# A change to a kernel

A Trainium2 kernel in raw Bass. Each change is traced through the code before it is run; then its result is given, and at the end why.

## The inputs

From the reference program:

~~~python
D_MODEL = 1024
BATCH = 1
SEQ = 512
DEPTH = 2
DEC_BATCH = 8
DEC_SEQ = 8
PAST_LEN = 1024
PAGE_SIZE = 128
HEAD_DIM = 64
SWA_WIDTH = D_MODEL // 2
N_Q_HEADS = SWA_WIDTH // HEAD_DIM
N_KV_HEADS = 2
Q_PER_KV = N_Q_HEADS // N_KV_HEADS
KV_WIDTH = N_KV_HEADS * HEAD_DIM
WINDOW = 128
ROPE_THETA = 500000.0
ROT_DIM = HEAD_DIM // 4
POOL_WINDOWS = (2, 4, 8, 16)
N_POOL_GROUPS = 4
POOL_WIDTH = D_MODEL // 4
POOL_GROUP = POOL_WIDTH // N_POOL_GROUPS
POOL_STATE = max(POOL_WINDOWS) - 1
N_MEM = 256
N_X_HEADS = 4
X_WIDTH = N_X_HEADS * HEAD_DIM
N_BRANCH = 3
IN_COLS = POOL_WIDTH + SWA_WIDTH + 2 * KV_WIDTH + X_WIDTH + N_BRANCH * D_MODEL
SPLITS = (POOL_WIDTH,
          POOL_WIDTH + SWA_WIDTH,
          POOL_WIDTH + SWA_WIDTH + KV_WIDTH,
          POOL_WIDTH + SWA_WIDTH + 2 * KV_WIDTH,
          POOL_WIDTH + SWA_WIDTH + 2 * KV_WIDTH + X_WIDTH)
D_FF = 256 * math.ceil(8 * D_MODEL / 3 / 256)
ALPHA = (2 * DEPTH) ** 0.25
BETA = (8 * DEPTH) ** -0.25
~~~

The reference program's inputs, by name, type and shape:

~~~text
x_prompt: float32 [1, 512, 1024]
x_sample: float32 [8, 8, 1024]
cache_swa_k: float32 [2, 8, 128, 2, 64]
cache_swa_v: float32 [2, 8, 128, 2, 64]
state_pool: float32 [2, 8, 15, 256]
cache_mem_k: float32 [2, 8, 256, 4, 64]
cache_mem_v: float32 [2, 8, 256, 4, 64]
mem_prompt: float32 [1, 256, 1024]
w_mem_k: float32 [2, 1024, 256]
w_mem_v: float32 [2, 1024, 256]
ffn1_w_gate: float32 [2, 1024, 2816]
ffn1_w_up: float32 [2, 1024, 2816]
ffn1_w_down: float32 [2, 2816, 1024]
ln1_g: float32 [2, 1024]
ln1_b: float32 [2, 1024]
w_in: float32 [2, 1024, 4352]
pool_mix: float32 [2, 4, 64, 64]
pool_scale: float32 [2, 256]
attn_sink: float32 [2, 8]
w_br_pool: float32 [2, 256, 1024]
w_br_swa: float32 [2, 512, 1024]
w_br_cross: float32 [2, 256, 1024]
w_o: float32 [2, 1024, 1024]
ln2_g: float32 [2, 1024]
ln2_b: float32 [2, 1024]
ffn2_w_gate: float32 [2, 1024, 2816]
ffn2_w_up: float32 [2, 1024, 2816]
ffn2_w_down: float32 [2, 2816, 1024]
ln3_g: float32 [2, 1024]
ln3_b: float32 [2, 1024]
~~~

## The kernel

This version passes the check below. Parts that the changes do not touch are left out, as marked.

~~~python
from contextlib import ExitStack
import concourse.bass as bass
from concourse import mybir
F32 = mybir.dt.float32
F32R = mybir.dt.float32r
ALU = mybir.AluOpType
ACT = mybir.ActivationFunctionType
AX = mybir.AxisListType
L = 2
P = 128
D = 1024
KC = D // P
T_PROMPT = 512
DEC_B, DEC_T = 8, 8
T = T_PROMPT + DEC_B * DEC_T
TH = T // 2
D_FF = 2816
FC = D_FF // P
HD = 64
WIN = 128
N_MEM = 256
N_BLK = T_PROMPT // WIN
POOL_STATE = 15
N_GATE_EARLY = 12
# ... lines 25 to 31 stand in the diff
Q_DOWN = {0: 22, 1: 81}
Q_IN = 34
Q_GATES = 39
# ... lines 35 to 40 stand in the diff
U_IN = 26
U_GATES = 31
U_MERGE = 37
U_WO = 47
USES = 77
GROUPS = [("swa_sample",), ("cross_sample",)]
for _n in range(N_BLK):
    GROUPS += [("swa", _n, 0), ("swa", _n, 1), ("cross", _n)]
# ... lines 49 to 60 left out
S_USE = {k: i for i, k in enumerate(S_ORDER)}
T_USE = {k: i for i, k in enumerate(T_ORDER)}
NS, NT = len(S_ORDER), len(T_ORDER)
C_COS, C_SIN, C_ID, C_ROT, C_ONES = 0, T, 2 * T, 2 * T + P, 2 * T + 2 * P
# ... lines 65 to 74 left out
TMP = XP_P + DEC_B * XP_S
def build(nc, wblk, x0, mem0, cst_d, par_d, mks_d, mvs_d, kcs_d, vcs_d, sps_d,
          y_out, kT_out, v_out, poolp_out, pools_out, mk_out, mv_out, kc_out, vc_out):
    with ExitStack() as ctx:
        def sb(name, shape, dt=F32):
            return ctx.enter_context(nc.sbuf_tensor(name, [P] + shape, dt))
        def sem(name):
            return ctx.enter_context(nc.semaphore(name))
        x = sb("x", [KC, T])
        xh, xl = sb("xh", [KC, T], F32R), sb("xl", [KC, T], F32R)
# ... lines 85 to 88 left out
        tmp = sb("tmp", [4, TMP])
# ... lines 90 to 93 left out
        region_bytes = 2 * FC * T * 4
# ... lines 95 to 129 left out
        pair = [ctx.enter_context(nc.psum_tensor(f"pair{i}", [P, 2, 512], F32)) for i in range(2)]
        S = ctx.enter_context(nc.psum_tensor("S", [P, 2, 512], F32))
# ... lines 132 to 134 left out
        ones = cst[:, C_ONES:C_ONES + P]
        def halves(t):
            return t[:, :, 0:TH]
# ... lines 138 to 145 left out
        blk_done = sem("blk_done")
        pair_free = [sem("pair_free0"), sem("pair_free1")]
        s_free, t_free = sem("s_free"), sem("t_free")
        x_hi = sem("x_hi")
        x_lo, x_lo_p = sem("x_lo"), sem("x_lo_p")
        x_full = sem("x_full")
        mem_hi, mem_ready = sem("mem_hi"), sem("mem_ready")
        h_hi, h_split = sem("h_hi"), sem("h_split")
        half_done = sem("half_done")
        sum_ready, mean_done, cent = sem("sum_ready"), sem("mean_done"), sem("cent")
        sq_ready, sq_used, std_ready, normed = sem("sq_ready"), sem("sq_used"), sem("std_ready"), sem("normed")
# ... lines 157 to 161 left out
        merge_sum, merge_hi, merge_ready = sem("merge_sum"), sem("merge_hi"), sem("merge_ready")
        small_set = sem("small_set")
        block = ctx.enter_context(nc.Block())
        def pq(l, off):
            return l * PAIRS + (PAIR_MEM + off)
        def n_use(l, off):
            return l * USES + (U_MEM + off)
# ... lines 169 to 172 left out
        def x_hi_count(l, n, h, c):
            return l * (3 * 2 * KC) + (n * 2 * KC + h * KC + c + 1)
        def norm_count(l, n, h, c):
            return l * (3 * 2 * KC) + (n * 2 * KC + h * KC + c + 1)
        def x_split(l, n, h, c):
            if c in BY_POOL:
                m = len(BY_POOL)
                return x_lo_p, l * (6 * m) + (n * 2 * m + h * m + BY_POOL.index(c) + 1)
# ... lines 181 to 196 stand in the diff
                    return t[:, :, 0:384].rearrange("p a (b k) -> p a b k", b=2)
                return t[:, 0:768].rearrange("p (a b k) -> p a b k", a=2, b=2)
            if kind == "cross_sample":
                if t is S:
                    return t[:, 0:1, :].rearrange("p a (b k) -> p a b k", b=2)
                return t[:, 0:512].rearrange("p (a b k) -> p a b k", a=1, b=2)
            if t is S:
                return t[:, :, :].rearrange("p a (b k) -> p a b k", b=2)
# ... lines 205 to 225 left out
        def _(sp):
# ... lines 227 to 231 left out
            def load_blocks(qq):
                for s in range(2):
                    b = sp.snap(qq * 2 + s)
                    src = wblk[bass.ds(b, 1), :, :].rearrange("o p n -> p (o n)")
                    sp.wait_ge(w_lo, b - 1)
                    sp.dma_start(raw[:, s, :], src).then_inc(raw_in[s], 16)
            with sp.Fori(1, PAIR_MEM + 1) as i:
                load_blocks(i)
            sp.wait_ge(pair_free[1], U_MEM + 1)
            sp.wait_ge(pair_free[0], U_MEM + 1)
# ... lines 242 to 248 left out
            with sp.Fori(0, L) as l:
# ... lines 250 to 253 left out
                src = lay(par_d)
                sp.wait_ge(x_full, x_full_count(l, 0))
                sp.dma_start(par[:, :], src).then_inc(par_in, 16)
# ... lines 257 to 259 left out
                sp.wait_ge(blk_done, pq(l, Q_IN) * 2)
# ... lines 261 to 265 left out
                with nc.allow_non_contiguous_dma(reason="15 columns per sequence"):
                    for c in range(2):
                        src = sps_d[bass.ds(l, 1), :, c, :, :].rearrange("o p b t -> p (o b) t")
                        sp.dma_start(xps[:, c, :, 0:POOL_STATE], src).then_inc(state_in, 16)
                with sp.Fori(35, 40) as i:
                    load_blocks(pq(l, 0) + i)
                src = lay(mvs_d)
                sp.wait_ge(scores_done, l * NG + 2)
                sp.dma_start(mcs[:, :, :].rearrange("p c k -> p (c k)"), src).then_inc(values_in, 16)
# ... lines 275 to 283 left out
                sp.wait_ge(pair_free[1], n_use(l, U_IN + 2) + 2)
                sp.dma_start(dvp, v[:, 3, :]).then_inc(stored, 16)
                sp.dma_start(dvs, v[0:64, 4, :]).then_inc(stored, 16)
                sp.wait_ge(pair_free[0], n_use(l, U_IN + 4) + 2)
                sp.wait_ge(pair_free[1], n_use(l, U_IN + 4) + 2)
# ... lines 289 to 295 left out
            sp.wait_ge(x_full, x_full_count(L, 0))
# ... lines 297 to 300 left out
        def _(act):
            act.sem_inc(pair_free[0], 1)
            act.sem_inc(pair_free[1], 1)
            act.sem_inc(s_free, 1)
            act.sem_inc(t_free, 1)
            act.sem_inc(x_full, 1)
            def round_w(qq, s, first=False):
                act.wait_ge(raw_in[s], (qq + 1) * 16)
                if not first:
                    act.wait_ge(blk_done, qq * 2 + s - 1)
                nc.scalar.activation(wh[:, s, :], raw[:, s, :], ACT.Copy).then_inc(w_hi, 1)
# ... lines 312 to 314 left out
            for s in range(2):
                round_w(0, s, first=True)
            act.wait_ge(x_in, 16)
            for h in range(2):
                for c in range(KC):
                    nc.scalar.activation(xh[:, c, half(h)], x[:, c, half(h)], ACT.Copy).then_inc(x_hi, 1)
            with act.Fori(0, L) as l:
                for what in range(2):
                    for s in range(2):
                        b = l * 4 + (2 * what + s)
                        act.wait_ge(blk_done, b + 1)
                        dst = mtmp[:, bass.ds(l, 1), :].rearrange("p o n -> p (o n)")
                        src = pair[s][:, 0, 0:N_MEM]
                        if what == 0:
                            nc.scalar.activation(dst[:, s * N_MEM:(s + 1) * N_MEM], src, ACT.Copy).then_inc(pair_free[s], 1)
                        else:
                            nc.scalar.activation(
                                dst[:, 2 * N_MEM:].rearrange("p (j f) -> p j f", j=2)[:, :, s * P:(s + 1) * P],
                                src.rearrange("p (j f) -> p j f", j=2), ACT.Copy).then_inc(pair_free[s], 1)
                        round_w(l * 2 + (what + 1), s)
            def prime(function):
                nc.scalar.activation(small[:, 60:61], small[:, 61:62], function)
            def ffn(l, f):
                prime(ACT.Silu)
                with act.Fori(0, FC) as j:
                    qq = pq(l, Q_GU[f]) + j
                    u = n_use(l, U_GU[f]) + j
                    act.wait_ge(blk_done, qq * 2 + 1)
                    act.wait_ge(pair_free[1], u + 1)
                    nc.scalar.activation(two(tmp[:, 0, 0:T]), halves(pair[0]), ACT.Silu).then_inc(pair_free[0], 1)
                    round_w(qq + 1, 0)
                    round_w(qq + 1, 1)
                    act.wait_ge(pair_free[1], u + 2)
                    nc.scalar.activation(Hh[:, bass.ds(j * T, T)], tmp[:, 1, 0:T], ACT.Copy).then_inc(h_hi, 1)
                with act.Fori(0, 11) as i:
                    for s in range(2):
                        round_w(pq(l, Q_DOWN[f]) + i + 1, s)
            def layer_norm(l, n, nxt):
                prime(ACT.Sqrt)
# ... lines 354 to 364 stand in the diff
                                         bias=eps[:, 0:1]).then_inc((std_ready, s_free)[h], 1)
                for h in range(2):
# ... lines 367 to 373 stand in the diff
                layer_norm(l, 0, pq(l, Q_IN))
                prime(ACT.Exp)
                def in_blk(off, s):
                    act.wait_ge(blk_done, pq(l, Q_IN + off) * 2 + s + 1)
                for i in range(5):
                    in_blk(i // 2, i % 2)
                    if i >= 2:
                        act.wait_ge(rope_done, l * 5 + i - 1)
                    nc.scalar.activation(two(tmp[:, i % 2, 0:T]), halves(pair[i % 2]), ACT.Copy,
                                         scale=HD ** -0.5 if i < 4 else 1.0).then_inc(pair_free[i % 2], 1)
                    round_w(pq(l, Q_IN + 1 + i // 2), i % 2)
                in_blk(2, 1)
                nc.scalar.activation(v[:, 0:4, :], pair[1][:, 0, :].rearrange("p (s c) -> p s c", s=4), ACT.Copy)
                nc.scalar.activation(v[0:64, 4, :], pair[1][0:64, 1, 0:P], ACT.Copy).then_inc(pair_free[1], 1)
                round_w(pq(l, Q_IN + 3), 1)
                for c in range(2):
                    in_blk(3, c)
                    nc.scalar.activation(two(xq[:, c, :]), halves(pair[c]), ACT.Copy, scale=HD ** -0.5).then_inc(pair_free[c], 1)
                    round_w(pq(l, Q_IN + 4), c)
                def softmax_exp(i):
# ... lines 394 to 396 left out
                    src = score_view(S if kind in ("cross", "cross_sample") else prob, kind)
                    dst = score_view(prob, kind)
                    na = 1 if kind == "cross_sample" else 2
                    for j in range(2 * na):
                        last = nc.scalar.activation(dst[:, j // 2, j % 2, f:], src[:, j // 2, j % 2, f:], ACT.Exp,
                                                    bias=small[:, j:j + 1], accum_out=small[:, 8 + j:9 + j])
                    if kind in ("cross", "cross_sample"):
                        last.then_inc(s_free, 1)
                        act.drain().then_inc(exp_done, 1)
# ... lines 406 to 419 left out
                def out_hi(i):
                    act.wait_ge(pv_done, l * NG + i + 1)
                    for dst, src in out_parts(i):
                        last = nc.scalar.activation(dst(yh), src, ACT.Copy)
                    last.then_inc(y_hi, 1)
                def pool_hi(c):
                    act.wait_ge(mix_done, l * 2 + c + 1)
                    nc.scalar.activation(two(yh[:, c, :]), halves(S), ACT.Copy, scale=par[:, P_SCALE + c:P_SCALE + c + 1]).then_inc(y_hi, 1)
                for i in range(NG):
# ... lines 429 to 435 left out
                    if i < 2:
                        in_blk(4, i)
                        nc.scalar.activation(xpp[:, i, POOL_STATE:POOL_STATE + TH], pair[i][:, 0, 0:TH], ACT.Copy)
                        nc.scalar.activation(xpp[:, i, POOL_STATE + TH:XP_P], pair[i][:, 1, 0:T_PROMPT - TH], ACT.Copy)
                        nc.scalar.activation(xps[:, i, :, POOL_STATE:XP_S],
                                             pair[i][:, 1, T_PROMPT - TH:TH].rearrange("p (b t) -> p b t", b=8),
                                             ACT.Copy).then_inc(pair_free[i], 1)
                        round_w(pq(l, Q_GATES), i)
                    else:
                        gi = i - 2
                        act.wait_ge(blk_done, pq(l, Q_GATES) * 2 + gi + 1)
                        nc.scalar.activation(two(gates[:, gi * T:(gi + 1) * T]), halves(pair[gi % 2]), ACT.Tanh,
                                             scale=0.5).then_inc(pair_free[gi % 2], 1)
                        round_w(pq(l, Q_GATES + 1 + gi // 2), gi % 2)
                copy_pt(NG - 1)
# ... lines 451 to 462 stand in the diff
                        else:
                            round_w(qq + 1, n % 2)
                            act.wait_ge(merge_sum, l * 8 + i * 4 + merge_order(mm) + 1)
                            m = i * 2 + mm
                            nc.scalar.activation(mgh[:, bass.ds(m * T, T)], tmp[:, merge_order(mm) % 2, 0:T],
                                                 ACT.Copy).then_inc(merge_hi, 1)
                with act.Fori(0, 3) as i:
                    for s in range(2):
                        round_w(pq(l, Q_WO) + i + 1, s)
# ... lines 472 to 475 left out
        def _(dve):
            def rest_w(qq, s):
                dve.wait_ge(w_hi, qq * 2 + s + 1)
                nc.vector.tensor_tensor(wl[:, s, :], raw[:, s, :], wh[:, s, :].bitcast(F32), ALU.subtract).then_inc(w_lo, 1)
# ... lines 480 to 483 left out
            nc.vector.tensor_tensor(meml[:, :, :], mem[:, :, :], memh[:, :, :].bitcast(F32), ALU.subtract).then_inc(mem_ready, 1)
            for s in range(2):
                rest_w(0, s)
            for h in range(2):
                for c in BY_DVE:
                    dve.wait_ge(x_hi, x_hi_count(0, 0, h, c))
                    nc.vector.tensor_tensor(xl[:, c, half(h)], x[:, c, half(h)], xh[:, c, half(h)].bitcast(F32),
                                            ALU.subtract).then_inc(x_lo, 1)
            with dve.Fori(1, PAIR_MEM + 1) as i:
                for s in range(2):
                    rest_w(i, s)
            def add_residual(m, s, x_whole):
                xm = x[:, bass.ds(m, 1), :].rearrange("p o t -> p (o t)")
                dve.wait_ge(x_full, x_whole)
                nc.vector.scalar_tensor_tensor(out=two(xm), in0=two(xm), scalar=ALPHA, in1=halves(pair[s]),
                                               op0=ALU.mult, op1=ALU.add).then_inc(pair_free[s], 1)
                dve.drain()
                nc.vector.tensor_tensor(tmp[:, 2, 0:T], tmp[:, 2, 0:T], xm, ALU.add)
                dve.drain()
            def ffn(l, f):
                with dve.Fori(0, FC) as j:
                    qq = pq(l, Q_GU[f]) + j
                    u = n_use(l, U_GU[f]) + j
                    rest_w(qq + 1, 0)
                    dve.drain()
                    dve.wait_ge(blk_done, qq * 2 + 2)
                    dve.wait_ge(pair_free[0], u + 2)
                    nc.vector.scalar_tensor_tensor(out=two(tmp[:, 1, 0:T]), in0=two(tmp[:, 0, 0:T]), scalar=0.5,
                                                   in1=halves(pair[1]), op0=ALU.mult, op1=ALU.mult).then_inc(pair_free[1], 1)
                    rest_w(qq + 1, 1)
                    dve.wait_ge(h_hi, l * (2 * FC) + (f * FC + 1) + j)
                    hj = bass.ds(j * T, T)
                    nc.vector.tensor_tensor(Hl[:, hj], tmp[:, 1, 0:T], Hh[:, hj].bitcast(F32), ALU.subtract).then_inc(h_split, 1)
                nc.vector.memset(tmp[:, 2, 0:T], 0.0)
                dve.drain()
                def down(i, steps):
                    for n in steps:
                        qq = pq(l, Q_DOWN[f] + n // 2) + i * 3
                        rest_w(qq + 1, n % 2)
                        if n % 3 == 2:
                            dve.wait_ge(blk_done, qq * 2 + n % 2 + 1)
# ... lines 525 to 528 left out
            def layer_norm(l, n, nxt, tail):
                def residual(h):
                    for m, s in tail:
# ... lines 532 to 534 left out
                        if h == 1:
                            last.then_inc(pair_free[s], 1)
                        dve.drain()
                        nc.vector.tensor_tensor(tmp[:, 2, half(h)], tmp[:, 2, half(h)], xm, ALU.add)
                    dve.drain().then_inc(sum_ready, 1)
                def center(h):
                    dve.wait_ge(mean_done, l * 6 + (2 * n + h + 1))
                    for c in range(KC):
                        nc.vector.tensor_tensor(x[:, c, half(h)], x[:, c, half(h)], TP[:, h, 0:TH], ALU.subtract).then_inc(cent, 1)
                def scale(h):
                    nc.vector.reciprocal(tmp[:, 3, half(h)], tmp[:, 3, half(h)])
                    dve.drain()
                    for c in range(KC + 1):
                        if c < KC:
                            g = par[:, P_LN + 16 * n + c:P_LN + 16 * n + c + 1]
                            xc = x[:, c, half(h)]
                            nc.vector.scalar_tensor_tensor(out=xc, in0=xc, scalar=g, in1=tmp[:, 3, half(h)],
                                                           op0=ALU.mult, op1=ALU.mult).then_inc(normed, 1)
                        if c - 1 in BY_DVE:
                            b = par[:, P_LN + 16 * n + 8 + c - 1:P_LN + 16 * n + 8 + c]
                            dve.wait_ge(x_hi, x_hi_count(l, n + 1, h, c - 1))
                            nc.vector.scalar_tensor_tensor(out=xl[:, c - 1, half(h)], in0=x[:, c - 1, half(h)], scalar=b,
                                                           in1=xh[:, c - 1, half(h)].bitcast(F32), op0=ALU.add,
                                                           op1=ALU.subtract).then_inc(x_lo, 1)
# ... lines 559 to 562 left out
                dve.wait_ge(blk_done, nxt * 2)
                residual(1)
                center(1)
                dve.drain().then_inc(t_free, 1)
# ... lines 567 to 571 left out
            with dve.Fori(0, L) as l:
# ... lines 573 to 580 left out
                def rope(i):
                    dst = q[:, i, :] if i < 4 else k[:, :]
                    dve.drain()
                    dve.wait_ge(rot_done, l * 5 + i + 1)
                    nc.vector.tensor_tensor(dst, tmp[:, i % 2, 0:T], cst[:, C_COS:C_COS + T], ALU.mult)
                    nc.vector.tensor_tensor(two(prob[:, 0:T]), two(cst[:, C_SIN:C_SIN + T]), halves(S), ALU.mult).then_inc(s_free, 1)
                    dve.drain()
                    nc.vector.tensor_tensor(dst, dst, prob[:, 0:T], ALU.add).then_inc(rope_done, 1)
# ... lines 589 to 602 left out
                for c in range(2):
                    dve.wait_ge(pair_free[c], n_use(l, U_IN + 3) + 2)
# ... lines 605 to 609 left out
                def softmax_max(i):
# ... lines 611 to 619 left out
                    elif kind == "swa_sample":
                        for a in range(2):
# ... lines 622 to 624 left out
                            last = nc.vector.tensor_tensor(p4[:, a, :, P:192], s4[:, a, :, P:192], m, ALU.add)
                        last.then_inc(s_free, 1)
                    masked = kind in ("swa", "swa_sample")
                    if masked:
                        dve.drain()
                    src = p4 if masked else s4
                    nj = 2 if kind == "cross_sample" else 4
                    last = nc.vector.tensor_reduce(small[:, 0:nj].rearrange("p (a b) -> p a b", b=2), src[:, :, :, f:],
                                                   AX.X, ALU.max, negate=True)
                    if masked:
                        dve.drain()
                        if kind == "swa":
                            kv = GROUPS[i][2]
                            nc.vector.tensor_tensor(small[:, 0:4], small[:, 0:4], small[:, 32 + 4 * kv:36 + 4 * kv], ALU.min)
                            dve.drain()
                            last = nc.vector.tensor_tensor(small[:, 4:8], small[:, 0:4],
                                                           par[:, P_SINK + 4 * kv:P_SINK + 4 * kv + 4], ALU.add)
                        else:
                            nc.vector.tensor_scalar(small[:, 0:4], small[:, 0:4], small[:, 40:41], None, ALU.min)
                            dve.drain()
                            last = nc.vector.tensor_scalar(small[:, 4:8], small[:, 0:4], par[:, P_SROW:P_SROW + 1], None, ALU.add)
                    last.then_inc(max_ready, 1)
                def softmax_div(i):
# ... lines 648 to 651 left out
                    if kind in ("swa", "swa_sample"):
                        nc.vector.tensor_tensor(small[:, 8:12], small[:, 8:12], small[:, 16:20], ALU.add)
                        dve.drain()
                    nc.vector.reciprocal(small[:, 20:20 + nj], small[:, 8:8 + nj])
                    dve.drain()
# ... lines 657 to 663 left out
                def out_lo(i):
                    dve.wait_ge(y_hi, y_before(i) + 1)
                    for dst, src in out_parts(i):
                        last = nc.vector.tensor_tensor(dst(yl), src, dst(yh).bitcast(F32), ALU.subtract)
                    last.then_inc(t_free, 1)
                def pool_lo(c):
                    dve.wait_ge(y_hi, l * (NG + 2) + 4 + 2 * c + 1)
                    nc.vector.scalar_tensor_tensor(out=two(yl[:, c, :]), in0=halves(S), scalar=par[:, P_SCALE + c:P_SCALE + c + 1],
                                                   in1=two(yh[:, c, :]).bitcast(F32), op0=ALU.mult, op1=ALU.subtract).then_inc(s_free, 1)
                for i in range(NG):
                    if i in (5, 6):
                        pool_lo(i - 5)
                    softmax_max(i)
                    softmax_div(i)
                    if i > 0:
                        out_lo(i - 1)
# ... lines 680 to 686 stand in the diff
                            o = merge_order(mm)
                            m = i * 2 + mm
                            gslot = (i * 2 + mm % 4) * 3
# ... lines 690 to 697 stand in the diff
                                ins = nc.vector.scalar_tensor_tensor(out=two(out), in0=two(g), scalar=1.0, in1=halves(ps),
                                                                     op0=ALU.add, op1=ALU.mult)
                                ins.then_inc((s_free, t_free, pair_free[n % 2])[b], 1)
                                if b:
                                    dve.drain()
                                    ins = nc.vector.tensor_tensor(acc, acc, tmp[:, 3, 0:T], ALU.add)
                                    if b == 2:
                                        ins.then_inc(merge_sum, 1)
                                    else:
                                        dve.drain()
                            dve.wait_ge(merge_hi, l * 8 + i * 4 + o + 1)
                            mt = bass.ds(m * T, T)
                            nc.vector.tensor_tensor(mgl[:, mt], acc, mgh[:, mt].bitcast(F32), ALU.subtract).then_inc(merge_ready, 1)
                nc.vector.memset(tmp[:, 2, 0:T], 0.0)
                dve.drain()
                with dve.Fori(0, 3) as i:
                    for s in range(2):
                        qq = pq(l, Q_WO) + i
                        rest_w(qq + 1, s)
                        dve.wait_ge(blk_done, qq * 2 + s + 1)
                        add_residual(i * 2 + s, s, x_full_count(l, 1))
                layer_norm(l, 1, pq(l, Q_GU[1]), [(6, 0), (7, 1)])
                ffn(l, 1)
                layer_norm(l, 2, pq(l, PAIRS), [(7, 1)])
        @block.gpsimd
# ... lines 723 to 740 stand in the diff
                            tmp[:, t, XP_P:TMP].rearrange("p (b t) -> p b t", b=DEC_B))
                src = (xpp[:, c, :].unsqueeze(1), xps[:, c, :, :])
                w, reach = 1, 0
                out = []
                bufs = [view(t0), view(t1)]
                for step in range(2 if c == 0 else 4):
                    dst = bufs[step % 2]
                    reach += w
                    for d, s in zip(dst, src):
                        n = s.shape[-1]
                        nc.gpsimd.tensor_tensor(d[:, :, reach:n], s[:, :, reach:n], s[:, :, reach - w:n - w], ALU.add)
                    pool.drain()
                    w *= 2
                    src = dst
                return bufs
            for h in range(2):
                for c in BY_POOL:
                    pool.wait_ge(x_hi, x_hi_count(0, 0, h, c))
                    nc.gpsimd.tensor_tensor(xl[:, c, half(h)], x[:, c, half(h)], xh[:, c, half(h)].bitcast(F32),
                                            ALU.subtract).then_inc(x_lo_p, 1)
            pool.wait_ge(cst_in, 16)
            with pool.Fori(0, L) as l:
# ... lines 763 to 766 left out
                for c in range(2):
                    pool.wait_ge(pair_free[c], n_use(l, U_IN + 4) + 2)
                    bufs = windows(c, 2, 3)
                    dp = tmp[:, c, 0:T_PROMPT]
                    ds_ = tmp[:, c, T_PROMPT:T].rearrange("p (b t) -> p b t", b=DEC_B)
                    for h in range(2):
                        a = slice(h * 64, h * 64 + 64)
                        iv = cst[a, C_INVW + c:C_INVW + c + 1]
                        wp, ws = bufs[h]
                        nc.gpsimd.tensor_scalar(dp[a, :], wp[a, 0, POOL_STATE:XP_P], iv, 0.0, ALU.mult, ALU.add)
                        nc.gpsimd.tensor_scalar(ds_[a], ws[a, :, POOL_STATE:XP_S], iv, 0.0, ALU.mult, ALU.add)
                    pool.drain()
                    for h in range(2):
                        a = slice(h * 64, h * 64 + 64)
# ... lines 781 to 783 left out
                    pool.drain()
                    nc.gpsimd.tensor_tensor(dp, dp, xpp[:, c, POOL_STATE:XP_P], ALU.subtract)
                    nc.gpsimd.tensor_tensor(ds_, ds_, xps[:, c, :, POOL_STATE:XP_S], ALU.subtract)
                    pool.drain().then_inc(diff_ready, 1)
# ... lines 788 to 790 left out
        def _(pe):
            def mm3(out, wt, xt, kk, nk, halves=(0, 1)):
                for h in halves:
                    nc.tensor.matmul(out(h), wt[0], xt[0](h), start=(kk == 0), stop=False)
                for h in halves:
                    nc.tensor.matmul(out(h), wt[0], xt[1](h), start=False, stop=False)
                for h in halves:
                    last = nc.tensor.matmul(out(h), wt[1], xt[0](h), start=False, stop=(kk == nk - 1))
                return last
            def wt(s, c):
                return wh[:, s, c * P:(c + 1) * P], wl[:, s, c * P:(c + 1) * P]
            def xs(t, c):
                return lambda h: t[:, c, h * TH:(h + 1) * TH]
            def begin(qq, s, u=None):
                pe.wait_ge(w_lo, qq * 2 + s + 1)
                if u is not None:
                    pe.wait_ge(pair_free[s], u + 1)
            def project(l, qq, s, u):
                begin(qq, s, u)
                for c in range(KC):
                    last = mm3(lambda h: pair[s][:, h, 0:TH], wt(s, c), (xs(xh, c), xs(xl, c)), c, KC)
                last.then_inc(blk_done, 1)
            def project_first(l, n, qq, u):
                begin(qq, 0, u)
                begin(qq, 1, u)
                for h in range(2):
                    for c in range(KC):
                        pe.wait_ge(*x_split(l, n, h, c))
                        for s in range(2):
                            last = mm3(lambda h: pair[s][:, h, 0:TH], wt(s, c), (xs(xh, c), xs(xl, c)), c, KC, (h,))
                            if h == 1 and c == KC - 1:
                                last.then_inc(blk_done, 1)
            pe.wait_ge(mem_ready, 1)
            with pe.Fori(0, L) as l:
                for s in range(2):
                    begin(l * 2, s, l * 2)
                    for c in range(KC):
                        last = mm3(lambda h: pair[s][:, 0, 0:N_MEM], wt(s, c),
                                   (lambda h: memh[:, c, :], lambda h: meml[:, c, :]), c, KC, (0,))
                    last.then_inc(blk_done, 1)
                for s in range(2):
                    begin(l * 2 + 1, s, l * 2 + 1)
                    for j in range(2):
                        js = slice(j * P, (j + 1) * P)
                        for c in range(KC):
                            w2 = wt(s, c)
                            last = mm3(lambda h: pair[s][:, 0, js], (memh[:, c, js], meml[:, c, js]),
                                       (lambda h: w2[0], lambda h: w2[1]), c, KC, (0,))
                    last.then_inc(blk_done, 1)
            def mean(l, n, h):
                pe.wait_ge(sum_ready, l * 6 + (2 * n + h + 1))
                if h == 0:
                    pe.wait_ge(t_free, t_count(l, f"mean{n}") + 1)
                nc.tensor.matmul(TP[:, h, 0:TH], ones, tmp[:, 2, half(h)], start=True, stop=True).then_inc(mean_done, 1)
            def variance(l, n, h):
                if h == 0:
# ... lines 847 to 863 stand in the diff
                mean(l, n, 1)
                variance(l, n, 1)
            def ffn(l, f):
                project_first(l, 2 * f, pq(l, Q_GU[f]), n_use(l, U_GU[f]))
                with pe.Fori(1, FC) as j:
                    for s in range(2):
                        project(l, pq(l, Q_GU[f]) + j, s, n_use(l, U_GU[f]) + j)
                def hidden(kk):
                    return [lambda h, t=t: t[:, kk * T + h * TH:kk * T + (h + 1) * TH] for t in (Hh, Hl)]
                def down(i, m, blocks):
                    for n in blocks:
# ... lines 875 to 880 stand in the diff
                            kk = 8 * n + c
# ... lines 882 to 888 stand in the diff
                down(3, 1, range(1))
                begin(pq(l, Q_DOWN[f] + 11), 0)
                begin(pq(l, Q_DOWN[f] + 11), 1)
                finish_halves(l, 2 * f, [(1, 8, hidden, 8, FC), (1, 6, hidden, 16, FC)])
            pe.wait_ge(cst_in, 16)
            with pe.Fori(0, L) as l:
                ffn(l, 0)
                def rotate(i):
                    pe.wait_ge(pair_free[i % 2], n_use(l, U_IN + i // 2) + 2)
                    pe.wait_ge(s_free, s_count(l, ("rot", i)) + 1)
                    for h in range(2):
                        last = nc.tensor.matmul(S[:, h, 0:TH], rot, tmp[:, i % 2, h * TH:(h + 1) * TH], start=True, stop=True)
                    last.then_inc(rot_done, 1)
                def scores(i):
                    g = GROUPS[i]
                    pe.wait_ge(s_free, s_count(l, ("scores", i)) + 1)
                    s4 = score_view(S, g[0])
                    if g[0] == "swa":
                        _, n, kv = g
                        a = slice(kv * HD, kv * HD + HD)
# ... lines 909 to 912 left out
                    elif g[0] == "cross":
                        pe.wait_ge(memkv_in, l * 32 + 32)
                        for j in range(4):
                            a = slice((j // 2) * HD, (j // 2) * HD + HD)
# ... lines 917 to 935 left out
                def transposes(i):
# ... lines 937 to 940 left out
                    if g[0] == "swa_sample":
                        for t in range(4):
                            cols = slice(t * P, (t + 1) * P)
# ... lines 944 to 956 left out
                def values(i):
# ... lines 958 to 977 left out
                    elif g[0] == "swa_sample":
                        for b in range(DEC_B):
                            cols = slice(b * 64, (b + 1) * 64)
# ... lines 981 to 993 left out
                def mix(c):
# ... lines 995 to 997 left out
                    for h in range(2):
                        last = nc.tensor.matmul(S[:, h, 0:TH], par[:, P_MIX + c * P:P_MIX + (c + 1) * P],
                                                tmp[:, c, h * TH:(h + 1) * TH], start=True, stop=True)
                    last.then_inc(mix_done, 1)
                project_first(l, 1, pq(l, Q_IN), n_use(l, U_IN))
                for i in range(2, 5):
                    project(l, pq(l, Q_IN + i // 2), i % 2, n_use(l, U_IN + i // 2))
                    rotate(i - 2)
                begin(pq(l, Q_IN + 2), 1, n_use(l, U_IN + 2))
                for t in range(5):
                    n = P if t < 4 else T - T_PROMPT
                    o = pair[1][0:n, 0, t * P:(t + 1) * P] if t < 4 else pair[1][0:n, 1, 0:P]
                    for c in range(KC):
                        w2 = wt(1, c)
                        xc = xh[:, c, t * P:t * P + n], xl[:, c, t * P:t * P + n]
                        last = mm3(lambda h: o, xc, (lambda h: w2[0], lambda h: w2[1]), c, KC, (0,))
                last.then_inc(blk_done, 1)
                rotate(3)
                rotate(4)
                for c in range(2):
                    project(l, pq(l, Q_IN + 3), c, n_use(l, U_IN + 3))
                for i in range(NG):
# ... lines 1020 to 1022 left out
                    if i < 2:
                        project(l, pq(l, Q_IN + 4), i, n_use(l, U_IN + 4))
                    else:
                        project(l, pq(l, Q_GATES + (i - 2) // 2), i % 2, n_use(l, U_GATES + (i - 2) // 2))
                    if i > 0:
                        values(i - 1)
                    if i in (4, 5):
                        mix(i - 4)
# ... lines 1031 to 1037 stand in the diff
                        if what < 3:
                            project(l, qq, s, u)
                            continue
                        begin(qq, s, u)
                        if n == 0:
                            pe.wait_ge(t_free, t_count(l, ("pv", NG - 1)) + 2)
                            pe.wait_ge(s_free, s_count(l, ("mix", 1)) + 2)
                        o = merge_order(mm)
                        for dst, tiles in ((pair[s], (6, 7)), (S, (0, 1)), (TP, (2, 3, 4, 5))):
                            if dst is S:
                                pe.wait_ge(s_free, l * NS + (S_USE[("merge", o)] + 1) + i * 4)
                            if dst is TP:
                                pe.wait_ge(t_free, l * NT + (T_USE[("merge", o)] + 1) + i * 4)
                            for j, c in enumerate(tiles):
                                last = mm3(lambda h: dst[:, h, 0:TH], wt(s, c), (xs(yh, c), xs(yl, c)), j, len(tiles))
# ... lines 1053 to 1060 stand in the diff
                            last = mm3(lambda h: pair[s][:, h, 0:TH], wt(s, c), merged(c), c, KC)
                        last.then_inc(blk_done, 1)
                for s in range(2):
                    begin(pq(l, Q_WO + 3), s, n_use(l, U_WO + 3))
                finish_halves(l, 1, [(0, KC, merged, 0, KC), (1, KC, merged, 0, KC)])
                ffn(l, 1)
def _tiles(w, cols, np):
    return w[:, cols].reshape(-1, P, P).transpose(1, 0, 2).reshape(P, -1)
def pack_weights(a, np):
    perm = np.array([(kv * 4 + g) * HD + d for g in range(4) for kv in range(2) for d in range(HD)])
    blocks = []
    for l in range(L):
        for w in (a["w_mem_k"][l], a["w_mem_v"][l]):
            blocks += [_tiles(w, slice(c * P, (c + 1) * P), np) for c in range(2)]
    pad = np.zeros((2 * P, P), np.float32)
    for l in range(L):
        def ffn(name):
            out = []
            for j in range(FC):
                for w in (a[name + "_w_gate"][l], a[name + "_w_up"][l]):
                    out.append(_tiles(w, slice(j * P, (j + 1) * P), np))
            for m in range(KC):
                w = np.concatenate([a[name + "_w_down"][l][:, m * P:(m + 1) * P], pad])
                out += [_tiles(w[n * 8 * P:(n + 1) * 8 * P], slice(0, P), np) for n in range(3)]
            return out
        blocks += ffn("ffn1")
        w = a["w_in"][l]
        pool, swq, k, v, xq, gate = np.split(w, [256, 768, 896, 1024, 1280], axis=1)
        early = [gate[:, b * D + m * P:b * D + (m + 1) * P] for m in range(4) for b in range(3)]
        for w in [swq[:, perm], k, v, xq, pool] + early:
# ... lines 1091 to 1102 stand in the diff
    assert len(blocks) == 2 * (PAIR_MEM + L * PAIRS + 1)
    return np.stack(blocks)
def constants(np):
    f = np.float32
    c = np.zeros((P, NCST), f)
    pos = np.concatenate([np.arange(T_PROMPT), np.tile(1024 + np.arange(DEC_T), DEC_B)]).astype(f)
    inv = np.power(f(500000.0), -np.arange(8, dtype=f) * f(2.0 / 16)).astype(f)
    ang = (pos[None, :] * inv[:, None]).astype(f)
# ... lines 1111 to 1119 left out
    c[:, C_ONES:C_ONES + P] = 1.0 / D
# ... lines 1121 to 1135 left out
def kernel(**inputs):
# ... lines 1137 to 1142 left out
    xs = a["x_sample"].reshape(DEC_B * DEC_T, D)
    par = np.zeros((L, P, NPAR), np.float32)
    for l in range(L):
        for n in range(3):
            for j, w in enumerate("gb"):
# ... lines 1148 to 1199 left out
~~~

## The check

Each version is built for the chip and then run in the instruction-level simulator with its race detector on. The run must end, and the outputs must be finite and agree with the reference within bounds. A version can fail by a data race, a semaphore race, a deadlock, NaN or inf, wrong values, a read of memory that it has not written, or a refusal by the build. The simulator fills memory that was never written with NaN and refuses most reads of bytes that still belong to an earlier tile. The race detector takes semaphore waits and drains, with what follows from them, as order. Queue order serves between TensorE's matmuls and transposes, except in the row-tile case below; on another engine it does not order a compute instruction's write after an earlier compute instruction's read, whatever the distance. It also counts as data races, when nothing orders them, two engines on one PSUM bank and 32-partition quadrant, reads included; two matmuls from different row tiles of one tiling mode into one bank and quadrant; and two Pool instructions in which different Q7 cores both read or both write the same 16 partitions, the cores being counted from each operand's start partition. A wait on an engine's compute instruction covers its earlier compute instructions. Most reads of SBUF or PSUM bytes last written under another tensor's name are refused, padding included.

## Change 1, to the kernel above

~~~diff
--- before.py
+++ after.py
@@ -25,7 +25,7 @@
 ALPHA = (2 * 2) ** 0.25
 LN_EPS = 1e-5
 NEG = -1.0e30
-BY_POOL = (1, 3, 5)
+BY_POOL = (1, 3, 5, 6)
 BY_DVE = tuple(c for c in range(KC) if c not in BY_POOL)
 PAIR_MEM = 4
 Q_GU = {0: 0, 1: 59}
@@ -35,6 +35,8 @@
 Q_MERGE = 45
 Q_WO = 55
 PAIRS = 93
+MERGE_STEPS = [(3, 0), (0, 4), (1, 4), (3, 1), (2, 4), (0, 5), (3, 4), (1, 5), (2, 5), (3, 5)]
+MERGED = (0, 1, 4, 5, 2, 3, 6, 7)
 U_MEM = 4
 U_GU = {0: 0, 1: 51}
 U_DOWN = {0: 22, 1: 73}
@@ -181,16 +183,14 @@
             m = len(BY_DVE)
             return x_lo, l * (6 * m) + (n * 2 * m + h * m + BY_DVE.index(c) + 1)
         def x_full_count(l, n):
-            return l * (3 * 2 * KC) + (n * 2 * KC + 1)
+            m = 2 * len(BY_DVE)
+            return l * (3 * m) + (n * m + 1)
+        def squares(h, c):
+            return tmp[:, c % 2, half(c // 2 % 2)]
         def half(h):
             return slice(h * TH, (h + 1) * TH)
-        def merge_steps():
-            out = []
-            for mm in range(2):
-                out += [(3, mm), (0, 4 + mm), (1, 4 + mm), (2, 4 + mm), (3, 4 + mm)]
-            return out
         def merge_order(mm):
-            return {0: 0, 4: 1, 1: 2, 5: 3}[mm]
+            return MERGED.index(mm)
         def score_view(t, kind):
             if kind == "swa_sample":
                 if t is S:
@@ -354,11 +354,12 @@
                 for h in range(2):
                     for c in range(KC):
                         act.wait_ge(cent, norm_count(l, n, h, c))
-                        if c >= 2:
-                            act.wait_ge(sq_used, norm_count(l, n, h, c - 2))
-                        nc.scalar.activation(tmp[:, c % 2, half(h)], x[:, c, half(h)], ACT.Square).then_inc(sq_ready, 1)
+                        if h == 1 or c >= 4:
+                            act.wait_ge(sq_used, norm_count(l, n, h, c - 4))
+                        nc.scalar.activation(squares(h, c), x[:, c, half(h)], ACT.Square).then_inc(sq_ready, 1)
+                        if h == 0 and c == 3:
+                            round_w(nxt, 0)
                     if h == 0:
-                        round_w(nxt, 0)
                         round_w(nxt, 1)
                     act.wait_ge(sq_used, norm_count(l, n, h, KC - 1))
                     nc.scalar.activation(tmp[:, 3, half(h)], S[:, h, 0:TH], ACT.Sqrt,
@@ -367,7 +368,11 @@
                     for c in range(KC):
                         act.wait_ge(normed, norm_count(l, n, h, c))
                         b = par[:, P_LN + 16 * n + 8 + c:P_LN + 16 * n + 8 + c + 1]
-                        nc.scalar.activation(xh[:, c, half(h)], x[:, c, half(h)], ACT.Identity, bias=b).then_inc(x_hi, 1)
+                        last = nc.scalar.activation(xh[:, c, half(h)], x[:, c, half(h)], ACT.Identity, bias=b)
+                        if c in BY_POOL:
+                            act.drain()
+                            last = nc.scalar.activation(x[:, c, half(h)], x[:, c, half(h)], ACT.Identity, bias=b)
+                        last.then_inc(x_hi, 1)
             with act.Fori(0, L) as l:
                 ffn(l, 0)
                 act.wait_ge(par_in, l * 16 + 16)
@@ -451,12 +456,12 @@
                 out_hi(NG - 1)
                 act.wait_ge(stored, (4 + 7 * (l + 1)) * 16)
                 with act.Fori(0, 2) as i:
-                    for n, (what, mm) in enumerate(merge_steps()):
+                    for n, (what, mm) in enumerate(MERGE_STEPS):
                         qq = pq(l, Q_MERGE + n // 2) + i * 5
                         act.wait_ge(blk_done, qq * 2 + n % 2 + 1)
                         if what < 3:
                             m_old = i * 2 + (mm - 4)
-                            act.wait_ge(merge_sum, l * 8 + i * 4 + 2 * (mm - 4) + 1)
+                            act.wait_ge(merge_sum, l * 8 + i * 4 + (mm - 4) + 1)
                             nc.scalar.activation(two(gates[:, bass.ds((m_old * 3 + what) * T, T)]), halves(pair[n % 2]),
                                                  ACT.Tanh, scale=0.5).then_inc(pair_free[n % 2], 1)
                             round_w(qq + 1, n % 2)
@@ -680,7 +685,7 @@
                     rest_w(pq(l, Q_GATES + i // 2), i % 2)
                 out_lo(NG - 1)
                 with dve.Fori(0, 2) as i:
-                    for n, (what, mm) in enumerate(merge_steps()):
+                    for n, (what, mm) in enumerate(MERGE_STEPS):
                         qq = pq(l, Q_MERGE + n // 2) + i * 5
                         rest_w(qq + 1, n % 2)
                         if what == 3:
@@ -690,8 +695,9 @@
                             acc = tmp[:, o % 2, 0:T]
                             dve.wait_ge(blk_done, qq * 2 + n % 2 + 1)
                             if mm >= 4:
-                                dve.wait_ge(pair_free[(n - 1) % 2], n_use(l, U_MERGE + (n - 1) // 2) + i * 5 + 2)
-                                dve.wait_ge(pair_free[n % 2], n_use(l, U_MERGE + (n - 2) // 2) + i * 5 + 2)
+                                for s in range(2):
+                                    n_gate = max(k for k in range(s, n, 2) if MERGE_STEPS[k][1] == mm)
+                                    dve.wait_ge(pair_free[s], n_use(l, U_MERGE + n_gate // 2) + i * 5 + 2)
                             for b, ps in enumerate((S, TP, pair[n % 2])):
                                 g = gates[:, bass.ds((gslot + b) * T, T)]
                                 out = acc if b == 0 else tmp[:, 3, 0:T]
@@ -723,18 +729,16 @@
         def _(pool):
             def finish_norm(l, n):
                 for h in range(2):
-                    for c in BY_POOL + BY_DVE:
-                        xc = x[:, c, half(h)]
+                    for c in BY_POOL:
+                        pool.wait_ge(x_hi, x_hi_count(l, n + 1, h, c))
+                        nc.gpsimd.tensor_tensor(xl[:, c, half(h)], x[:, c, half(h)], xh[:, c, half(h)].bitcast(F32),
+                                                ALU.subtract).then_inc(x_lo_p, 1)
+                for h in range(2):
+                    for c in BY_DVE:
                         b = par[:, P_LN + 16 * n + 8 + c:P_LN + 16 * n + 8 + c + 1]
-                        if c in BY_POOL:
-                            pool.wait_ge(x_hi, x_hi_count(l, n + 1, h, c))
-                        else:
-                            pool.wait_ge(*x_split(l, n + 1, h, c))
-                        nc.gpsimd.tensor_tensor(xc, xc, b.to_broadcast([P, TH]), ALU.add).then_inc(x_full, 1)
-                        if c in BY_POOL:
-                            pool.drain()
-                            nc.gpsimd.tensor_tensor(xl[:, c, half(h)], xc, xh[:, c, half(h)].bitcast(F32),
-                                                    ALU.subtract).then_inc(x_lo_p, 1)
+                        pool.wait_ge(*x_split(l, n + 1, h, c))
+                        nc.gpsimd.tensor_tensor(x[:, c, half(h)], x[:, c, half(h)], b.to_broadcast([P, TH]),
+                                                ALU.add).then_inc(x_full, 1)
             def windows(c, t0, t1):
                 def view(t):
                     return (tmp[:, t, 0:XP_P].unsqueeze(1),
@@ -847,17 +851,17 @@
                     pe.wait_ge(s_free, s_count(l, f"var{n}") + 1)
                 for c in range(KC):
                     pe.wait_ge(sq_ready, norm_count(l, n, h, c))
-                    nc.tensor.matmul(S[:, h, 0:TH], ones, tmp[:, c % 2, half(h)], start=(c == 0),
+                    nc.tensor.matmul(S[:, h, 0:TH], ones, squares(h, c), start=(c == 0),
                                      stop=(c == KC - 1)).then_inc(sq_used, 1)
             def finish_halves(l, n, parts):
                 for h in range(2):
                     for s, (p, tiles, moving, k0, nk) in enumerate(parts):
                         for c in range(tiles):
                             last = mm3(lambda h: pair[p][:, h, 0:TH], wt(s, c), moving(k0 + c), k0 + c, nk, (h,))
+                            if h == 1 and s == 0 and c == 4:
+                                mean(l, n, 0)
                         if h == 1:
                             last.then_inc(blk_done, 1)
-                            if s == 0:
-                                mean(l, n, 0)
                         elif s == 1:
                             last.then_inc(half_done, 1)
                 variance(l, n, 0)
@@ -875,6 +879,7 @@
                         nb = 3 * m + n
                         qq = pq(l, Q_DOWN[f] + nb // 2) + i * 3
                         begin(qq, nb % 2)
+                        pe.wait_ge(h_split, l * (2 * FC) + (f * FC + min(8 * n + 8, FC)))
                         if n == 0:
                             pe.wait_ge(pair_free[m], n_use(l, U_DOWN[f]) + i + 1)
                         for c in range(8 if n < 2 else 6):
@@ -882,7 +887,6 @@
                             last = mm3(lambda h: pair[m][:, h, 0:TH], wt(nb % 2, c), hidden(kk), kk, FC)
                         last.then_inc(blk_done, 1)
                 with pe.Fori(0, 3) as i:
-                    pe.wait_ge(h_split, l * (2 * FC) + (f + 1) * FC)
                     for m in range(2):
                         down(i, m, range(3))
                 down(3, 0, range(3))
@@ -1031,7 +1035,7 @@
                 transposes(NG - 1)
                 values(NG - 1)
                 with pe.Fori(0, 2) as i:
-                    for n, (what, mm) in enumerate(merge_steps()):
+                    for n, (what, mm) in enumerate(MERGE_STEPS):
                         s = n % 2
                         qq = pq(l, Q_MERGE + n // 2) + i * 5
                         u = n_use(l, U_MERGE + n // 2) + i * 5
@@ -1053,8 +1057,15 @@
                         last.then_inc(blk_done, 1)
                 def merged(c):
                     return [lambda h, t=t: t[:, c * T + h * TH:c * T + (h + 1) * TH] for t in (mgh, mgl)]
-                with pe.Fori(0, 3) as i:
-                    pe.wait_ge(merge_ready, l * 8 + 8)
+                for s in range(2):
+                    begin(pq(l, Q_WO), s, n_use(l, U_WO))
+                for n, c in enumerate(MERGED):
+                    pe.wait_ge(merge_ready, l * 8 + n + 1)
+                    for s in range(2):
+                        last = mm3(lambda h: pair[s][:, h, 0:TH], wt(s, c), merged(c), n, KC)
+                        if n == KC - 1:
+                            last.then_inc(blk_done, 1)
+                with pe.Fori(1, 3) as i:
                     for s in range(2):
                         begin(pq(l, Q_WO) + i, s, n_use(l, U_WO) + i)
                         for c in range(KC):
@@ -1091,12 +1102,10 @@
             blocks += [_tiles(w, slice(c * P, (c + 1) * P), np) for c in range(w.shape[1] // P)]
         br = np.concatenate([a["w_br_pool"][l], a["w_br_swa"][l][perm], a["w_br_cross"][l]])
         for i in range(2):
-            for mm in range(2):
+            for what, mm in MERGE_STEPS:
                 m = 2 * i + mm
-                blocks.append(_tiles(br, slice(m * P, (m + 1) * P), np))
-                for b in range(3):
-                    blocks.append(_tiles(gate, slice(b * D + (m + 4) * P, b * D + (m + 5) * P), np))
-                blocks.append(_tiles(br, slice((m + 4) * P, (m + 5) * P), np))
+                src, c0 = (br, 0) if what == 3 else (gate, what * D)
+                blocks.append(_tiles(src, slice(c0 + m * P, c0 + (m + 1) * P), np))
         blocks += [_tiles(a["w_o"][l], slice(m * P, (m + 1) * P), np) for m in range(KC)]
         blocks += ffn("ffn2")
     blocks += [np.zeros((P, KC * P), np.float32)] * 2
~~~

### Trace

1. Hunks in order.
- `BY_POOL` gains chunk 6; `BY_DVE` becomes (0,2,4,7). Touches `xl`, `x_lo`, `x_lo_p`.
- `MERGE_STEPS` and `MERGED` replace `merge_steps()`; `merge_order` becomes an index.
- `x_full_count` counts 8 per norm; `squares` names four half-rows of `tmp` rows 0 and 1.
- ACT `layer_norm`: square reuse distance 4, `round_w(nxt, 0)` moved up, ACT adds the bias into `x` for `BY_POOL`.
- ACT, DVE and PE merge loops follow the new order; the `merge_sum` and gate waits change.
- Pool `finish_norm`: `xl` for `BY_POOL` first, then the bias for `BY_DVE`.
- PE: `squares` operand, `mean(l, n, 0)` inside a chain, `h_split` wait per block, first W_o pair chunk by chunk.
- `pack_weights` emits the merge blocks in `MERGE_STEPS` order.

2. Split counts. Pool's increments of `x_lo_p` run h outer, c in `BY_POOL`: 8 per norm and 24 per layer with m=4, matching `l * (6 * m) + (n * 2 * m + h * m + index + 1)`. DVE's `scale` takes `c - 1` ascending, so chunk 7 falls at c=8, the last trip of `range(KC + 1)`. `x_lo` agrees. The start-up loops add 8 each, which is n=0.

3. `x_full`. The ACT start adds 1 and Pool adds one per `BY_DVE` chunk and half: 8 per norm, 24 per layer. `x_full_count(L, 0)` = 49 = 1 + 48, so the final wait is reachable. Question: does it cover the `BY_POOL` columns that ACT now writes? Pool waits `x_hi_count(l, n + 1, 1, 6)` before its first `x_full` increment, and `x_hi` sits on the second activation, the write of `x`. That write therefore precedes every `x_full` increment of the norm. Chunk 7's ACT read of `x` and `par` reaches Pool through DVE's `x_hi` wait and `x_lo`. The `par` reload and the output DMA are covered.

4. The new in-place write. ACT reads `x` for `xh`, then `act.drain()`, then writes `x`. The drain separates read and write. The DVE write of `x` is ordered by `normed`. DVE's own `xl` reads only `BY_DVE` chunks. Pool reads `x` after `x_hi` and computes (x+b) minus `xh`, the right remainder. Pool's write of `x` in a `BY_DVE` chunk waits `x_split`, after DVE's read and, through it, ACT's. Pool's operands in `finish_norm` start at partition 0, so its cores keep to their own partitions. Identity with a `[P, 1]` bias has the form already used for `xh`. No race remains here.

5. Squares. Slots by c: 0 → row 0 low half, 1 → row 1 low, 2 → row 0 high, 3 → row 1 high, 4 → slot 0 again. For h=0, c=4 ACT waits for `norm_count(...,0)`, one matmul used. For h=1, c=0 the argument is -4: 8 - 4 + 1 = 5, exactly h=0 chunk 4, the last reader of slot 0. For h=1, c=7 it is 12, chunk 3 of h=1. Correct.

6. Does h=0 now write high halves that somebody still reads? After the FFN, DVE's last reads of rows 0 and 1 (`Hl`, the Silu product) precede its `cent`, which ACT waits on. After the merge, ACT's read of acc is followed by `merge_hi`, waited by DVE before `cent`. Residual and scale use rows 2 and 3. The previous norm's PE reads end with the `sq_used` wait at KC-1. All three paths are ordered.

7. `round_w(nxt, 0)` after c=3 waits `blk_done` 2·nxt-1, the end of slot 0 in the last pair. PE reaches that with only `mean(l, n, 0)` between. That mean needs `sum_ready` from `residual(0)`. The four lines before `dve.wait_ge(blk_done, nxt * 2)` are left out; but in the old code ACT rounded `nxt` only after all h=0 squares, which need `cent`, so `residual(0)` cannot lie behind a wait on that rounding. The first four squares need only `cent`. Chunk 4 needs `sq_used` from `variance(l, n, 0)`, which PE issues after both `blk_done`. ACT's `round_w` precedes it without needing variance. No cycle.

8. The mean inside the chain at h=1, s=0, c=4. It writes TP half 0, another bank than `pair[p][:, 1]`. The Trainium skill's PSUM page says a starting matmul clears written-bits only over its own bank and quadrants, so the open pair group survives. Both part lists have 8 tiles at s=0, so c=4 occurs, and `last` is not reassigned by `mean`.

9. Merge order. Slots by n: 0:(3,0) pair 0, 1:(0,4) pair 1, 2:(1,4), 3:(3,1) pair 1, 4:(2,4), 5:(0,5), 6:(3,4), 7:(1,5), 8:(2,5), 9:(3,5). Branch steps 0,3,6,9 give o = 0,1,2,3 in program order on PE, ACT and DVE, so `merge_sum`, `merge_hi`, S and TP uses count upward. A gate for mm=4 overwrites the slot of mm=0 and waits `merge_sum` +1; mm=5 waits +2, which is o=1 at n=3. Both match the old reader.

10. Gate readiness at DVE. For n=6, s=0 picks k=4 and s=1 picks k=1: waits U_MERGE+2+2 and U_MERGE+0+2. Gates sit at n=1,2,4, so all are covered. For n=9, s=0 gives 8 and s=1 gives 7; n=5 is an earlier ACT instruction. `max` is never empty. For i=1 the `i * 5` shift applies. Acc row o%2: row 0 is rewritten at o=2 after ACT's `merge_hi` and after the drains inside o=1, which follow DVE's own `mgl` read.

11. Merge progress. At n=3 ACT rounds the next weights before waiting `merge_sum`; DVE does `rest_w`, then the sum, then waits `merge_hi`. ACT n=5 waits only on DVE n=3. The same alternation holds at n=6 and n=9. At i=1, n=8 and 9 prepare pair 45+4+5+1 = 55 = `Q_WO`. No cycle.

12. Packing. Ten blocks per i as before; `what == 3` takes `br` columns m*P, others `gate` at what*D + m*P with m = 2i+mm, the same columns as the old `(m + 4)`. Block position equals n, so `Q_MERGE + n // 2` holds.

13. First W_o pair. `merge_ready` rises for m = 0,1,4,5 then 2,3,6,7, which is `MERGED`. Wait n+1 thus covers chunk c. Start is at n=0 and stop at n=7; four banks hold four groups. `blk_done` rises for s=0 then s=1, as ACT's `round_w` expects. Trips 1 and 2 keep `U_WO + i`.

14. `h_split`. Block n reads kk = 8n..8n+7, or to 21; waits are 8, 16, 22 beyond the base. Each increment follows DVE's wait on `h_hi`, so `Hh` and `Hl` are both written. Starting early uses `pair[0]` only after `pair_free[0]`, while DVE reads `pair[1]`. The tail runs after a wait for 22.

15. The riskiest new access is ACT's in-place write of `x`, which rests on `act.drain()` and on Pool's `x_hi` wait before any `x_full`. The merge reorder rests on consistent counts. No printed line leaves an access unordered or a count unreachable; the left-out residual and layer-norm lines carry the remaining uncertainty. The forecast is a pass.

Verdict before the run: it passes the check (chance of passing: 88 in 100).

### Result

The version passed the check.

## Why change 1 passed

A near version deadlocked:

~~~text
DeadlockException: Deadlock detected!
simulate(): machine quiescent with 7 timeline(s) still parked — deadlock:
  Core 0: DVE waits for ACT, ACT waits for DVE.
  The program has branches, so an instruction said to be still to come may never run.
  Core 0: DVE is stuck at I-2862 (TensorTensor, kernel.py:484): w_hi (Sem113) is 105 and must be >= 106. ACT I-525 (Activation, kernel.py:311) adds 1 on each pass of its loop, and ACT is stuck in that loop at I-8928; 47 more instructions would add to it.
[cut]
~~~

From that version to this one:

~~~diff
--- before.py
+++ after.py
@@ -462,5 +462,5 @@
                         if what < 3:
                             m_old = i * 2 + (mm - 4)
-                            act.wait_ge(merge_sum, l * 8 + i * 4 + 2 * (mm - 4) + 1)
+                            act.wait_ge(merge_sum, l * 8 + i * 4 + (mm - 4) + 1)
                             nc.scalar.activation(two(gates[:, bass.ds((m_old * 3 + what) * T, T)]), halves(pair[n % 2]),
                                                  ACT.Tanh, scale=0.5).then_inc(pair_free[n % 2], 1)
~~~

The easiest place to break was the wait that lets ACT overwrite a gate slot. Under `MERGE_STEPS`, DVE's branch sums come at n=0, 3, 6 and 9, in the order mm = 0, 1, 4, 5. A gate for mm=5 reuses the slot that mm=1 read, so it needs the second sum of the trip. `act.wait_ge(merge_sum, l * 8 + i * 4 + (mm - 4) + 1)` asks for exactly that, and the sum at n=3 supplies it.

The near version kept `2 * (mm - 4) + 1`. At n=5, step (0, 5), it asks for a third sum, which DVE makes only at n=6. ACT calls `round_w(qq + 1, n % 2)` after that wait, while DVE at n=5 first runs `rest_w(qq + 1, n % 2)`, which needs that rounding.

The message fits: `w_hi` 106 is `qq * 2 + s + 1` with qq=52 and s=1. In layer 0 that is PAIR_MEM 4 plus 48, and 48 is 45 + 5 // 2 + 1, so n=5, i=0. ACT's wait is likely the `merge_sum` one, since the message names only I-8928.

The rule comes from the code: an awaited increment must not lie behind something the waiter still owes. The old order had (3, 1) before (0, 5) as its third sum, so 3 was right there.

On a chip. No chip run of this version is shown, and a pass in the simulator leaves that open.

The trace in hindsight. The forecast was right. Step 9 decided it: mm=5 waits for +2, which is o=1 at n=3. Step 11 added that ACT at n=5 depends only on DVE at n=3, the link the near version broke. Step 15 ranked the in-place write of `x` as riskiest, but the merge counts it also cites are what the near run tests.

Step 7 rested partly on the left-out lines before `dve.wait_ge(blk_done, nxt * 2)`, inferring from the old order that `residual(0)` does not wait for the next pair's rounding. The pass settles that doubt for the simulator, along with the residual and layer-norm lines left open in step 15.

To carry over. When a change reorders steps shared by several engines, recompute each counted wait from the new order, and check that the awaited increment does not come after work that the waiting engine itself must still release.
